# A change to a kernel

A Trainium2 kernel in raw Bass. Each change is traced through the code before it is run; then its result is given, and at the end why.

## The inputs

From the reference program:

~~~python
D_MODEL = 1024
BATCH = 1
SEQ = 256
DEPTH = 1
N_MEM = 256
EPS = 1e-6
NEG = -1e30
A_HEADS = 16
A_HEAD_DIM = 64
A_WIDTH = A_HEADS * A_HEAD_DIM
MOBA_BLOCK = 256
MOBA_TOPK = 3
MOBA_Q_CHUNK = 32
ROPE_THETA = 10000.0
B_HEADS = 8
B_KEY_DIM = 128
B_VAL_DIM = D_MODEL // B_HEADS
B_KEY_WIDTH = B_HEADS * B_KEY_DIM
B_VAL_WIDTH = B_HEADS * B_VAL_DIM
HGRN_CHUNK = 64
X_HEADS = 4
X_HEAD_DIM = D_MODEL // X_HEADS
FFN_HIDDEN = ((8 * D_MODEL + 3 * 256 - 1) // (3 * 256)) * 256
IN_WIDTHS = (A_WIDTH, A_WIDTH, A_WIDTH, B_KEY_WIDTH, B_KEY_WIDTH, B_VAL_WIDTH, B_VAL_WIDTH, D_MODEL, D_MODEL)
IN_WIDTH = A_WIDTH * 3 + B_KEY_WIDTH * 2 + B_VAL_WIDTH * 2 + D_MODEL * 2
DEPTH_2 = 2
N_MIXERS = 4
HEAD_DIM = 64
Q_BLOCK = 128
D_FF = 2816
NEG_2 = -1e30
FORCE = 1e9
NSA_HQ = 16
NSA_HKV = 4
CMP_BLOCK = 32
CMP_STRIDE = 16
CMP_HIDDEN = 256
SEL_BLOCK = 64
SEL_TOPK = 16
NSA_WINDOW = 512
NSA_IN = NSA_HQ * HEAD_DIM + 6 * NSA_HKV * HEAD_DIM + 3 * NSA_HQ
DIFF_H = 8
GDN_H = 8
def setup_inputs(seed=0):
    out = dict(first_inputs(seed))
    for name, value in second_inputs(seed + 1).items():
        if name != "x":
            out[name + "_2"] = value
    return out
def setup_inputs(seed=0):
    import zlib
    import numpy as np
    out = dict(_drawn_inputs(seed))
    spreads = {}
    factors = {'norm_mix_g': 3.833,
     'hgrn_norm_g': 5.602,
     'norm_x_g': 8.0,
     'norm_mem_g': 8.0,
     'norm_ffn_g': 2.885,
     'ffn1_norm_2': 4.095,
     'mix_norm_2': 2.791,
     'ffn2_norm_2': 5.061,
     'nsa_q_norm_2': 8.0,
     'nsa_k_norm_2': 8.0,
     'nsa_cmp_pos_2': 7.91,
     'diff_q_norm_2': 5.183,
     'diff_k_norm_2': 6.27,
     'diff_subln_2': 6.478}
    for name, (base, spread) in spreads.items():
        noise = np.random.default_rng([zlib.crc32(name.encode()), seed]).standard_normal(out[name].shape)
        drawn = base * np.exp(spread * noise) if base else spread * noise
        out[name] = __import__('jax').numpy.asarray(drawn.astype(out[name].dtype))
    for name, factor in factors.items():
        out[name] = (out[name] * factor).astype(out[name].dtype)
    return out
~~~

## The kernel

This version passes the check below. Parts that the changes do not touch are left out, as marked.

~~~python
import math
from contextlib import ExitStack
import numpy as np
import concourse.bass as bass
from concourse import mybir
D = 1024
S = 256
FF = 2816
EPS = 1e-6
NEG = -1e30
LAM_INIT = 0.8 - 0.6 * math.exp(-0.3 * 1)
PCOLS = {}
def _pcols():
    at = 0
    for name, n in (
        ("norm_mix_g", 8), ("hgrn_norm_g", 8), ("norm_x_g", 8), ("norm_mem_g", 8), ("norm_ffn_g", 8),
        ("ffn1_0", 8), ("ffn1_1", 8), ("mix_0", 8), ("mix_1", 8), ("ffn2_0", 8), ("ffn2_1", 8),
        ("lb0", 8), ("lb1", 8), ("nsa_q", 1), ("nsa_k0", 1), ("nsa_k1", 1), ("nsa_k2", 1),
        ("diff_q", 1), ("diff_k", 1), ("subln", 1), ("pos_k", 16), ("pos_v", 16),
    ):
        PCOLS[name] = (at, n)
        at += n
    return at
NPAR = _pcols()
CCOLS = {}
def _ccols():
    at = 0
    for name, n in (
        ("ident", 128), ("ones64", 128), ("ones128", 128), ("rot", 128), ("dist", 384), ("causal", 384),
        ("invf", 1), ("eps", 1), ("halfpi", 1), ("one", 128),
    ):
        CCOLS[name] = (at, n)
        at += n
    return at
NCON = _ccols()
NSLOPE = [float(np.float32(2.0) ** np.float32(-8.0 * (i + 1) / 16)) for i in range(16)]
DSLOPE = [float(np.float32(2.0) ** np.float32(-8.0 * (i + 1) / 8)) for i in range(8)]
HALVES = (64, 32, 16, 8, 4, 2, 1)
def constants():
    c = np.zeros((128, NCON), np.float32)
    def put(name, a):
        at, n = CCOLS[name]
        c[:, at:at + n] = a
# ... lines 44 to 63 left out
def compressed_constants():
    t = (np.arange(128)[:, None] + 128 * np.arange(2)[None, :]).reshape(128, 2, 1, 1)
    dc = t - (16 * np.arange(15) + 31).reshape(1, 1, 1, 15)
    sl = np.array(NSLOPE, np.float32).reshape(1, 1, 16, 1)
    bias = np.where(dc >= 0, -sl * dc, NEG).reshape(128, 480)
    mask = np.broadcast_to(dc >= 0, (128, 2, 16, 15)).reshape(128, 480)
    return np.ascontiguousarray(np.concatenate([bias, mask], 1).astype(np.float32))
def level_masks():
    s, t = np.arange(128)[:, None], np.arange(128)[None, :]
    m = [(s // (2 * h) == t // (2 * h)) & (s % (2 * h) < h) & (t % (2 * h) >= h) for h in HALVES]
    return np.stack(m + [s == t], 1).astype(np.float32)
def program(nc, A, out, probe=None):
# ... lines 76 to 78 left out
    i32 = mybir.dt.int32
    ALU = mybir.AluOpType
    ACT = mybir.ActivationFunctionType
    X = mybir.AxisListType.X
    add, sub, mult, amax = ALU.add, ALU.subtract, ALU.mult, ALU.max
    ctx = ExitStack()
    with ctx:
        def sb(name, shape, dt=f32):
            return ctx.enter_context(nc.sbuf_tensor(name, shape, dt))
        def sem(name):
            return ctx.enter_context(nc.semaphore(name))
        NRAW, NW = 3, 3
        RAW = sb("RAW", [128, NRAW, 2048])
        WH = sb("WH", [128, NW, 2048], f32r)
        WL = sb("WL", [128, NW, 2048], f32r)
        DGM = sb("DGM", [128, 2, 128])
        XR = sb("XR", [128, 2, 2048], f32r)
        H = sb("H", [128, 2, D])
        PAR = sb("PAR", [128, NPAR])
        CON = sb("CON", [128, NCON])
        MSK = sb("MSK", [128, 8, 128], u8)
        NSB = 4
        SB = sb("SB", [128, NSB, 384])
        NPT = 3
        PT = sb("PT", [128, NPT, 384])
        NTMP = 3
        TMP = sb("TMP", [128, NTMP, 512])
        STAT = sb("STAT", [128, 768])
        NA, NB = 4, 5
        FA = sb("FA", [128, NA * 2048])
        with nc.sbuf_tensor("XF", [128, 2, FF * 2], f32r) as XF:
            pass
        with nc.sbuf_tensor("XS", [128, 2, 2048], f32r) as XS:
            pass
        FB = sb("FB", [128, NB * 2048 + 1024 + 2048])
        EA = FB[:, NB * 2048:NB * 2048 + 3072]
        E0, F0 = EA[:, 0:1024], EA[:, 1024:3072]
        COS, SIN = E0[:, 0:256], E0[:, 256:512]
        BIA = E0[:, 0:768].rearrange("p (n c) -> p n c", n=2)
        SH = EA.rearrange("p (h c) -> p h c", c=384)
        banks = [ctx.enter_context(nc.psum_tensor(f"bank{i}", [128, 512], f32)) for i in range(8)]
# ... lines 120 to 124 left out
        plan = []
        def schedule(own, eng):
            count = dict.fromkeys(sems, 0)
            seen = {}
            def hold(waits):
                for w in waits:
                    if isinstance(w, list):
                        hold(w)
                    elif w is not None and seen.get(w[1], 0) < w[2]:
                        seen[w[1]] = w[2]
                        eng.wait_ge(w[0], w[2])
            def op(q, fn, *waits, sig=True):
                if sig:
                    count[q] += 1
                if q == own:
                    hold(waits)
                    ins = fn(eng)
                    if sig:
                        ins.then_inc(sems[q], 1)
                return (sems[q], q, count[q]) if sig else None
            def dma(q, fn, s, name, value, *waits):
                if q == own:
                    hold(waits)
                    fn(eng).then_inc(s, 16)
                return (s, name, value)
            def now():
                return [(sems[q], q, count[q]) for q in sems if count[q]]
            def pe(fn, *w, sig=False):
                return op("pe", fn, *w, sig=sig)
            def act(fn, *w):
                return op("act", fn, *w)
            def dve(fn, *w):
                return op("dve", fn, *w)
            def pool(fn, *w):
                return op("pool", fn, *w)
            stat_at = [0]
            def stat(n):
                a = stat_at[0]
                stat_at[0] += n
                assert stat_at[0] <= 768, "STAT"
                return STAT[:, a:a + n]
            def F(i):
                if i == 0:
                    return F0
                return FA[:, (i - 1) * 2048:i * 2048] if i <= NA else FB[:, (i - 1 - NA) * 2048:(i - NA) * 2048]
            def tiles(ap, t):
                return ap.rearrange("p (k t) -> p k t", t=t)
            def bc(ap, n, axis):
                u = ap.unsqueeze(axis)
                shape = list(u.shape)
                shape[axis] = n
                return u.to_broadcast(shape)
            def load_small(dst, src, q="sp"):
                return dma(q, lambda e: e.dma_start(dst[1], src), s_in[dst[0]], "in_" + dst[0], 16)
            t_x = load_small(("x", H[:, :, :]), A["x"].rearrange("(j p) d -> p j d", p=128))
            t_con = load_small(("con", CON[:, :]), A["con"], "act")
            t_par = load_small(("par", PAR[:, :]), A["par"], "act")
            def par(name, i=None):
                at, n = PCOLS[name]
                return PAR[:, at:at + n] if i is None else PAR[:, at + i:at + i + 1]
            def con(name):
                at, n = CCOLS[name]
                return CON[:, at:at + n]
# ... lines 188 to 194 left out
            def queue_loads():
                while wt["loaded"] < len(plan):
                    u = wt["loaded"]
                    if u >= NRAW and u - NRAW not in known:
                        return
                    src, n, whole = plan[u]
                    t_raw[u] = dma("sp", lambda e: e.dma_start(RAW[:, u % NRAW, 0:n], src), s_raw[u % NRAW], f"raw{u % NRAW}",
                                   16 * (u // NRAW + 1), raw_free[u % NRAW])
                    wt["loaded"] += 1
            def split_next():
                u = wt["split"]
                wt["split"] += 1
                src, n, whole = plan[u]
                raw = RAW[:, u % NRAW, 0:n]
                if whole:
                    parts[u] = (raw, t_raw[u], None)
                    return
                i = wt["slot"] % NW
                wt["slot"] += 1
                hi, lo = WH[:, i, 0:n], WL[:, i, 0:n]
                a = act(lambda e: e.activation(hi, raw, ACT.Copy), t_raw[u], part_free[i])
                d = (pool if u < 36 and u % 3 == 2 else dve)(lambda e: e.tensor_tensor(lo, raw, hi.bitcast(f32), sub), a)
                raw_free[u % NRAW] = d
                known.add(u)
                parts[u] = ((hi, lo), d, i)
            def load(src, n, whole=False):
                u = wt["asked"]
                wt["asked"] += 1
                if own is None:
                    plan.append((src, n, whole))
                    return (RAW[:, 0, 0:n] if whole else (WH[:, 0, 0:n], WL[:, 0, 0:n])), None, u
                while wt["split"] < min(u + NW, len(plan)):
                    queue_loads()
                    split_next()
                queue_loads()
                return parts[u][0], parts[u][1], u
            def used(u, tok):
                if own is None:
                    return
                if plan[u][2]:
                    raw_free[u % NRAW] = tok
                    known.add(u)
                else:
                    part_free[parts[u][2]] = tok
            bank_free = [[] for _ in range(8)]
            of_kind = {"main": (0, 1, 2), "open": (3,), "aux": (4, 5, 6, 7)}
            turn = dict.fromkeys(of_kind, 0)
            def bank(kind):
                i = of_kind[kind][turn[kind] % len(of_kind[kind])]
                turn[kind] += 1
                free, bank_free[i] = bank_free[i], []
                return i, banks[i], free
            def release(i, *toks):
                bank_free[i] = list(toks)
            def mm(o, l, r, start, stop, *w, sig=False):
                return pe(lambda e: e.matmul(o, l, r, start=start, stop=stop), *w, sig=sig)
            def mm2(o, l, r, start, stop, *w, sig=False):
                mm(o, l[0], r[0], start, False, *w)
                mm(o, l[0], r[1], False, False)
                return mm(o, l[1], r[0], False, stop, sig=sig)
            def at_k(x, k, a, n):
                return x[0][:, k, a:a + n], x[1][:, k, a:a + n]
            def wview(w, n=256):
                return [z.rearrange("p (k n) -> p k n", n=n) for z in w]
            def unit_T(src, x, t_x):
                w, tok, u = load(src, 2048)
                i, b, free = bank("main")
                w = wview(w)
                for m in range(2):
                    for k in range(8):
                        t = mm2(b[:, m * 256:m * 256 + 256], at_k(w, k, m * 128, 128), at_k(x, k, 0, 256), k == 0, k == 7,
                                tok, t_x, free, sig=(k == 7))
                used(u, t)
                return i, b, t
            def proj_T(src, c, x, t_x):
                return [unit_T(src[2 * c + n], x, t_x) for n in range(2)]
            def proj_N(src, c, x, t_x):
                res = [bank("main"), bank("main")]
                ts = [None, None]
                for n in range(2):
                    w, tok, u = load(src[2 * c + n], 2048)
                    w = wview(w)
                    for j, (i, b, free) in enumerate(res):
                        for k in range(8):
                            ts[j] = mm2(b[:, n * 256:n * 256 + 256], at_k(x, k, j * 128, 128), at_k(w, k, 0, 256), k == 0, k == 7,
                                        tok, t_x, free, sig=(k == 7))
                    used(u, ts[1])
                return [(i, b, t) for (i, b, free), t in zip(res, ts)]
            def two(buf):
                return tiles(buf[:, 0, :], 256), tiles(buf[:, 1, :], 256)
            def parts_of(src, t_src, buf, at_, n, free):
                hi, lo = buf[:, 0, at_:at_ + n], buf[:, 1, at_:at_ + n]
                a = act(lambda e: e.activation(hi, src, ACT.Copy), t_src, free)
                return dve(lambda e: e.tensor_tensor(lo, src, hi.bitcast(f32), sub), a, t_src, free)
            tmp_at = [0]
            tmp_free = [[] for _ in range(NTMP)]
            def tmp():
                i = tmp_at[0] % NTMP
                tmp_at[0] += 1
                return i, TMP[:, i, :], tmp_free[i]
            def rstd_of(ss, tok, n, scale):
                r = stat(n)
                a = act(lambda e: e.activation(r, ss, ACT.Ln, bias=eps, scale=scale), tok, t_con)
                return r, act(lambda e: e.activation(r, r, ACT.Exp, scale=-0.5), a)
            def norm_stats(src, t_src, junk, free):
# ... lines 300 to 315 left out
            def norm_T(src, t_src, g, xs_buf, buf, free):
                return turn_T(norm_rows(src, t_src, xs_buf, free), g, buf, free)
            def norm_rows(src, t_src, xs_buf, free, dg=None):
                r, tr = norm_stats(src, t_src, tiles(xs_buf, D), free)
                x = fr = None
                if dg is None:
                    x, q, fr = tmp()
                    dg = tiles(q[:, 0:256], 128)
                t_dg = [dve(lambda e, j=j: e.tensor_scalar(dg[:, j, :], ident, r[:, j:j + 1], None, mult), tr, fr) for j in range(2)]
                return src, x, dg, t_dg
# ... lines 326 to 349 left out
            def add_rows(res, n0, t_H, factor=1.0):
                toks = []
                for j, (i, b, t) in enumerate(res):
                    h = H[:, j, n0:n0 + 512]
                    if factor == 1.0:
                        ev = dve(lambda e, h=h, b=b: e.tensor_tensor(h, h, b[:, :], add), t, t_H)
                    else:
                        ev = dve(lambda e, h=h, b=b: e.scalar_tensor_tensor(h, b[:, :], factor, h, mult, add), t, t_H)
                    release(i, ev)
                    toks.append(ev)
                return toks
            def out_proj(w_src, x, t_x, t_H):
                toks = []
                for c in range(2):
                    toks += add_rows(proj_N(w_src, c, x, t_x), c * 512, t_H)
                return toks
            def ffn(g, w_in, w_out, t_H, factor, free):
                xT, t_xT = norm_T(H, t_H, g, F(0), XR, free)
                av = tiles(XF[:, 0, :], 256), tiles(XF[:, 1, :], 256)
                t_act = []
                for c in range(11):
                    ig, bg, tg = unit_T(w_in[c], xT, t_xT)
                    iu, bu, tu = unit_T(w_in[11 + c], xT, t_xT)
                    o = F(1)[:, c % 4 * 512:c % 4 * 512 + 512]
                    a = act(lambda e, o=o, bg=bg: e.activation(o, bg[:, :], ACT.Silu), tg, free, t_act[c - 4] if c >= 4 else None)
                    release(ig, a)
                    d = dve(lambda e, o=o, bu=bu: e.tensor_tensor(o, o, bu[:, :], mult), a, tu)
                    release(iu, d)
                    t_act.append(parts_of(o, d, XF, c * 512, 512, free))
                op("act", lambda e: e.preload_act_table_set("natural_log_exp_and_others"), sig=False)
                bs = [bank(x) for x in ("main", "main", "main", "open")]
                for c in range(11):
                    w, tok, u = load(w_out[c], 2048)
                    wv = wview(w, 1024)
                    for q, (i, b, fr) in enumerate(bs):
                        j, n = q % 2, q // 2
                        for k in range(2):
                            kk = 2 * c + k
                            t = mm2(b[:, :], at_k(av, kk, j * 128, 128), at_k(wv, k, n * 512, 512), kk == 0, kk == 21,
                                    tok, t_act[c], fr if kk == 0 else None, sig=(k == 1))
                        if c == 10:
                            bs[q] = (i, b, t)
                    used(u, t)
                return add_rows(bs[0:2], 0, t_H, factor) + add_rows(bs[2:4], 512, t_H, factor)
            sb_slots = [[SB[:, n, :], []] for n in range(NSB)]
            pt_free = [[] for _ in range(NPT)]
            def scores(m, slot, diag):
                i, b, fr = bank("aux")
                mm(b[:, 0:128], m["q"](0), m["k"][:, 0:128], True, True, fr, m["ready"])
                t = mm(b[:, 128:384], m["q"](1), m["k"], True, True, sig=True)
                s = slot[0]
                sc = m["scale"]
                bias, t_bias = m["bias"]()
                d = dve(lambda e: e.scalar_tensor_tensor(s, b[:, 0:384], sc, bias, mult, add), t, t_bias, slot[1])
                m.get("bias_used", lambda t: None)(d)
                release(i, d)
                st = stat(4)
                d0 = dve(lambda e: e.tensor_reduce(st[:, 0:1], s[:, 0:128], X, amax, negate=True), d)
                d1 = dve(lambda e: e.tensor_reduce(st[:, 1:2], s[:, 128:384], X, amax, negate=True), d)
                a0 = act(lambda e: e.activation(s[:, 0:128], s[:, 0:128], ACT.Exp, bias=st[:, 0:1], accum_out=st[:, 2:3]), d0)
                a1 = act(lambda e: e.activation(s[:, 128:384], s[:, 128:384], ACT.Exp, bias=st[:, 1:2], accum_out=st[:, 3:4]), d1)
                r = st[:, 2:4]
                d = dve(lambda e: e.reciprocal(r, r), a0, a1)
                if m.get("factor") is not None:
                    f, t_f = m["factor"]
                    d = dve(lambda e: e.tensor_tensor(r, r, f, mult), d, t_f)
                m["P"], m["slot"] = (s, [a0, a1]), slot
                if diag is not None:
                    m["D"] = diag
                    dg = tiles(diag[0], 128)
                    m["tD"] = [dve(lambda e, j=j: e.tensor_scalar(dg[:, j, :], ident, r[:, j:j + 1], None, mult), d, diag[1]) for j in range(2)]
                    return
                p0 = pool(lambda e: e.tensor_scalar(s[:, 0:128], s[:, 0:128], r[:, 0:1], None, mult), d)
                p1 = pool(lambda e: e.tensor_scalar(s[:, 128:384], s[:, 128:384], r[:, 1:2], None, mult), d)
                m["P"] = s, [p0, p1]
            xposed = [0]
            def turn_over(m):
                i, b, fr = bank("aux")
                ms = [m["minus"], m] if m.get("minus") is not None else [m]
                for c in range(3):
                    for n, mn in enumerate(ms):
                        s, t_s = mn["P"]
                        o = b[:, c * 128:c * 128 + 128]
                        if "D" in mn:
                            t = mm(o, s[:, c * 128:c * 128 + 128], mn["D"][0][:, (128 if c else 0):(256 if c else 128)],
                                   n == 0, n == len(ms) - 1, t_s, mn["tD"], fr, sig=(c == 2 and n == len(ms) - 1))
                        else:
                            t = pe(lambda e, c=c, o=o, s=s: e.transpose(o, s[:, c * 128:c * 128 + 128], ident),
                                   t_s, fr, sig=(c == 2))
                for mn in ms:
                    mn["slot"][1] = [t]
                    if "D" in mn:
                        mn["D"][1] = [t]
                n = xposed[0] % NPT
                xposed[0] += 1
                p = PT[:, n, :]
                a = act(lambda e: e.activation(p, b[:, 0:384], ACT.Copy), t, pt_free[n])
                release(i, a)
                m["PT"], m["pslot"] = (p, a), n
            def weigh(m, o, fr, start=True, stop=True):
                p, t = m["PT"]
                v = m["v"]
                mm(o, v(0), p[:, 0:256], start, False, t, fr, m["v_ready"])
                t = mm(o[:, 128:256], v(1), p[:, 256:384], False, stop, sig=True)
                pt_free[m["pslot"]] = [t]
                return t
            def head(buf, h):
                b = h % 2 * 64
                return tiles(buf, 256)[b:b + 64, h // 2, :]
            def attention(maps, done, slots=None, diags=None, lag=2):
                n = len(maps)
                slots = slots or sb_slots
                for i in range(n + lag + 2):
                    if i < n:
                        scores(maps[i], slots[i % len(slots)], diags[i % len(diags)] if diags else None)
                    if 0 <= i - lag < n and maps[i - lag].get("v") is not None:
                        turn_over(maps[i - lag])
                    if 0 <= i - lag - 1 < n and maps[i - lag - 1].get("v") is not None:
                        done(maps[i - lag - 1])
                    yield
            def pairs_out(put, kind):
                state = {}
                ends = []
                def done(m, first=True, last=True):
                    h = m["h"]
                    if first and h % 2 == 0:
                        state["b"] = bank(kind)
                    i, b, fr = state["b"]
                    rows = h % 2 * 64
                    t = weigh(m, b[rows:rows + 64, 0:256], fr, first, last)
                    if last and h % 2 == 1:
                        a = put(b[:, 0:256], t, h // 2)
                        release(i, a)
                        ends.append(a)
                    return t
                return done, ends, state
            behind = []
            def later(fn, unit=True):
                behind.append((fn, unit))
                while sum(x[1] for x in behind) > 1 or (behind and not behind[0][1]):
                    behind.pop(0)[0]()
            def flush():
                while behind:
                    behind.pop(0)[0]()
            def run(*gens):
                live = [g for g in gens]
                while live:
                    for g in list(live):
                        if next(g, "end") == "end":
                            live.remove(g)
            def rows_rstd(src, t_src, ones, dst, t_dst=None):
                n, q, fr = tmp()
                a = act(lambda e: e.activation(q, src, ACT.Square), t_src, fr)
                i, b, fr = bank("aux")
                t = mm(b[:, :], ones, q, True, True, a, fr, t_con, sig=True)
                tmp_free[n] = [t]
                a2 = act(lambda e: e.activation(dst, b[:, :], ACT.Ln, bias=eps), t, t_dst)
                release(i, a2)
                return a, act(lambda e: e.activation(dst, dst, ACT.Exp, scale=-0.5), a2)
            xT, t_xT = norm_T(H, t_x, "norm_mix_g", F(0), XR, None)
            x_rows = now()
            l0, l1, lb, oml = stat(8), stat(8), stat(8), stat(8)
            d = dve(lambda e: e.tensor_tensor(lb, par("lb0"), par("lb1"), amax), t_par)
            d0 = dve(lambda e: e.tensor_tensor(l0, par("lb0"), lb, sub), d)
            d1 = dve(lambda e: e.tensor_tensor(l1, par("lb1"), lb, sub), d)
            a0 = act(lambda e: e.activation(l0, l0, ACT.Exp), d0)
            a1 = act(lambda e: e.activation(l1, l1, ACT.Exp), d1)
            d = dve(lambda e: e.tensor_tensor(l1, l0, l1, add), a0, a1)
            d = dve(lambda e: e.reciprocal(l1, l1), d)
            d = dve(lambda e: e.tensor_tensor(lb, l0, l1, mult), d)
            t_lb = dve(lambda e: e.tensor_scalar(oml, lb, -1.0, 1.0, mult, add), d)
            QA, KA, VA, GA, BT, KB, IB, OG, QB = [F(i) for i in range(1, 10)]
            OA, GB = QA, H[:, :, :].rearrange("p j d -> p (j d)")
            rope_done, t_msk = [], []
            def tables():
                MSKF = GA[:, 0:1024].rearrange("p (n t) -> p n t", t=128)
                POSI = QA[:, 0:256].bitcast(i32)
                t_m = load_small(("msk", MSKF), A["msk"])
                t_pos = load_small(("pos", POSI), A["pos"])
                t_msk.append(dve(lambda e: e.tensor_copy(MSK[:, :, :], MSKF), t_m))
                ang, kk, rr = F(2)[:, 0:256], F(2)[:, 256:512], F(2)[:, 512:768]
                d = dve(lambda e: e.tensor_copy(ang, POSI), t_pos)
                d = dve(lambda e: e.tensor_scalar(ang, ang, con("invf"), None, mult), d, t_con)
                d = dve(lambda e: e.tensor_scalar(kk, ang, 1.0 / (2 * math.pi), 12582912.0, mult, add), d)
                d = dve(lambda e: e.tensor_scalar(kk, kk, 12582912.0, None, sub), d)
                c1 = 6.28125
                c2 = float(np.float32(round((2 * math.pi - c1) * 2 ** 19) / 2 ** 19))
                c3 = float(np.float32(2 * math.pi - c1 - c2))
                d = dve(lambda e: e.scalar_tensor_tensor(rr, kk, -c1, ang, mult, add), d)
                d = dve(lambda e: e.scalar_tensor_tensor(rr, kk, -c2, rr, mult, add), d)
                d = dve(lambda e: e.scalar_tensor_tensor(rr, kk, -c3, rr, mult, add), d)
                d = dve(lambda e: e.tensor_scalar(rr, rr, 3.141592, -3.141592, ALU.min, amax), d)
                d2 = dve(lambda e: e.scalar_tensor_tensor(ang, rr, -1.0, rr, mult, amax), d)
                t_sin = act(lambda e: e.activation(SIN, rr, ACT.Sin), d)
                t_cos = act(lambda e: e.activation(COS, ang, ACT.Sin, scale=-1.0, bias=con("halfpi")), d2)
                op("act", lambda e: e.preload_act_table_set("natural_log_exp_and_others"), sig=False)
                rope_done.extend([t_sin, t_cos])
            def sigmoid(dst, src, t_src, scale=1.0, free=None):
                a = act(lambda e: e.activation(dst, src, ACT.Exp, scale=-1.0), t_src, free)
                a2 = act(lambda e: e.activation(dst, dst, ACT.Ln, bias=con("one")[:, 0:1]), a, t_con)
                return a, act(lambda e: e.activation(dst, dst, ACT.Exp, scale=-1.0), a2)
            ready = {}
            def w_in_chunks():
                def half(buf, at_):
                    return buf[:, at_:at_ + 512]
                def group(name, c0, post):
                    ends = []
                    for c in range(2):
                        for n in range(2):
                            res = unit_T(A["w_in"][2 * (c0 + c) + n], xT, t_xT)
                            later(lambda res=res, at_=c * 1024 + n * 512: ends.extend(post(at_, *res)))
                        yield
                    later(lambda: ready.update({name: ends}), False)
# ... lines 563 to 577 left out
                def post_q(at_, i, b, t):
                    o = half(QB, at_)
                    a, dd = sigmoid(o, b[:, :], t)
                    dd = dve(lambda e: e.scalar_tensor_tensor(o, b[:, :], 128.0 ** -0.5, o, mult, mult), dd)
                    release(i, dd)
                    return [dd]
# ... lines 584 to 598 left out
                def post_gate(buf, silu, free=None):
                    def post(at_, i, b, t):
                        o = half(buf, at_)
                        a, dd = sigmoid(o, b[:, :], t, free=free)
                        if silu:
                            dd = dve(lambda e: e.tensor_tensor(o, o, b[:, :], mult), dd)
                            release(i, dd)
                        else:
                            release(i, a)
                        return [dd]
                    return post
                def values(name, c0, buf):
                    ends = []
                    for c in range(2):
                        for j, (i, b, t) in enumerate(proj_N(A["w_in"], c0 + c, xT, t_xT)):
                            o = tiles(buf, D)[:, j, c * 512:c * 512 + 512]
                            a = act(lambda e, o=o, b=b: e.activation(o, b[:, :], ACT.Copy), t)
                            release(i, a)
                            ends.append(a)
                        yield
                    ready[name] = ends
                yield from group("b", 8, post_f)
                yield from group("qb", 6, post_q)
                tables()
                yield from group("qa", 0, post_rope(QA))
                yield from group("ka", 2, post_rope(KA))
                flush()
                yield from values("va", 4, VA)
                yield from values("ib", 10, IB)
                yield from group("og", 12, post_gate(OG, True))
                while "levels" not in ready:
                    yield
                yield from group("ga", 14, post_gate(GA, False, ready["levels"]))
                yield from group("gb", 16, post_gate(GB, False, ready["levels"]))
                flush()
                ready["x_free"] = now()
            OUT_A = {}
            def moba():
                while "va" not in ready:
                    yield
                maps = []
                for h in range(16):
                    maps.append(dict(
                        h=h, q=lambda j, h=h: head(QA, h)[:, j * 128:j * 128 + 128], k=head(KA, h),
                        bias=lambda: (con("causal"), t_con), scale=0.125, ready=ready["qa"] + ready["ka"],
                        v=lambda s, h=h: tiles(VA, D)[:, s, h * 64:h * 64 + 64], v_ready=ready["va"]))
                done, ends, _ = pairs_out(lambda src, t, n: dve(lambda e: e.tensor_copy(tiles(OA, 256)[:, n, :], src), t), "open")
# ... lines 646 to 648 left out
            def hgrn():
# ... lines 650 to 655 left out
                def products(QK, toks, mask, lhs, rhs, free):
# ... lines 657 to 670 left out
                    return ends
                products(None, base, 7, KB, QB, None)
                yield
                pair = (GA, GB)
                free = [t_msk, [t_msk, x_rows]]
                def prepare(lv):
                    hs, QK, fr = HALVES[lv], pair[lv % 2], free[lv % 2]
                    v = "p (g two s) -> p g two s"
                    q4, b4, k4, o4 = [z.rearrange(v, two=2, s=hs) for z in (QB, BT, KB, QK)]
                    bm = b4[:, :, 0, hs - 1:hs].to_broadcast([128, 1024 // hs, hs])
                    dd = dve(lambda e: e.tensor_tensor(o4[:, :, 1, :], b4[:, :, 1, :], bm, sub), base, fr)
                    pp = pool(lambda e: e.tensor_tensor(o4[:, :, 0, :], bm, b4[:, :, 0, :], sub), base, fr)
                    a = act(lambda e: e.activation(QK, QK, ACT.Exp), dd, pp)
                    dd = dve(lambda e: e.tensor_tensor(o4[:, :, 1, :], o4[:, :, 1, :], q4[:, :, 1, :], mult), a)
                    pp = pool(lambda e: e.tensor_tensor(o4[:, :, 0, :], o4[:, :, 0, :], k4[:, :, 0, :], mult), a)
                    return QK, [dd, pp]
                made = prepare(0)
                yield
                for lv in range(len(HALVES)):
                    QK, toks = made
                    if lv + 1 < len(HALVES):
                        made = prepare(lv + 1)
                    free[lv % 2] = products(QK, toks, lv, QK, QK, None)
                    yield
                QK = GB
                b3, o3, q3, k3 = [z.rearrange("p (h b c) -> p h b c", h=8, b=2) for z in (BT, QK, QB, KB)]
                end = b3[:, :, 0, 127:128].to_broadcast([128, 8, 128])
                fr = free[1]
                pp = pool(lambda e: e.tensor_tensor(o3[:, :, 0, :], end, b3[:, :, 0, :], sub), base, fr)
                a1 = act(lambda e: e.activation(o3[:, :, 1, :], b3[:, :, 1, :], ACT.Exp), base, fr)
                a0 = act(lambda e: e.activation(o3[:, :, 0, :], o3[:, :, 0, :], ACT.Exp), pp)
                dd = dve(lambda e: e.tensor_tensor(o3[:, :, 1, :], o3[:, :, 1, :], q3[:, :, 1, :], mult), a1)
                pp = pool(lambda e: e.tensor_tensor(o3[:, :, 0, :], o3[:, :, 0, :], k3[:, :, 0, :], mult), a0)
                for g in range(2):
                    i, b, fr = bank("aux")
# ... lines 706 to 719 left out
                OB = F(2)
# ... lines 721 to 779 left out
            KX, VX, QX = F(7), F(8), F(1)
# ... lines 781 to 802 left out
            PX, PXT = tiles(F(4), 512), tiles(F(9), 512)
# ... lines 804 to 846 left out
            FG = F(4)[:, 0:1024]
# ... lines 848 to 856 left out
            def head_norm(res, o, gcol, half_free, fr):
                i, b, t = res
                n, r, f2 = tmp()
                a, tr = rows_rstd(b[:, :], t, ones64, r, f2)
                dd = dve(lambda e: e.scalar_tensor_tensor(o, b[:, :], gcol, r, mult, mult), tr, fr, t_par)
                release(i, dd)
                tmp_free[n] = [dd]
                return dd
            free = now()
            xT, t_xT = norm_T(H, t_H, "mix_0", F(0), XR, free)
            QN, KDUP, VN, CMP, BLK = F(1), F(2), F(3), F(4), F(5)
# ... lines 868 to 872 left out
            def post_c(n, i, b, t):
                cv = tiles(CMP[:, n * 1024:n * 1024 + 1024], 256)
                bv = tiles(b[:, :], 256)
                es = []
                for h in range(4):
                    src = bv[h % 2 * 64:h % 2 * 64 + 64, h // 2, :]
                    es.append(act(lambda e, cv=cv, h=h, src=src: e.activation(cv[0:64, h, :], src, ACT.Copy), t, free))
                    es.append(act(lambda e, cv=cv, h=h, src=src: e.activation(cv[64:128, h, 0:255], src[:, 1:256], ACT.Copy), t, free))
                release(i, es[-1])
                t_c.append(es)
# ... lines 883 to 898 left out
            def values(n):
                i, b, fr = bank("main")
                w, tok, u = load(A["nsa_w_in"][7 + 2 * n], 2048)
                w = wview(w)
                for j in range(2):
                    for k in range(8):
                        t = mm2(b[:, j * 256:j * 256 + 256], at_k(xT, k, j * 128, 128), at_k(w, k, 0, 256), k == 0, k == 7,
                                tok, fr, sig=(k == 7))
                used(u, t)
                a = act(lambda e, n=n, b=b: e.activation(vn[n], tiles(b[:, :], 256), ACT.Copy), t, free)
                release(i, a)
                t_v.append(a)
            gates = stat(96)
            def gate():
                w, tok, u = load(A["nsa_gate"], 384)
                w = wview(w, 48)
                i, b, fr = bank("main")
                for j in range(2):
                    for k in range(8):
                        t = mm2(b[:, j * 48:j * 48 + 48], at_k(xT, k, j * 128, 128), at_k(w, k, 0, 48), k == 0, k == 7, tok, fr, sig=(k == 7))
                used(u, t)
                a, t_gate = sigmoid(gates, b[:, 0:96], t)
                release(i, a)
                return t_gate
# ... lines 923 to 943 left out
            KC = F(6)[:, 0:64]
            VC = F(6)[:, 64:320].rearrange("p (h d) -> p h d", d=64)
            HID = F(6)[:, 320:576].rearrange("p (k h n) -> p k h n", k=2, n=32)
            def compression():
# ... lines 948 to 951 left out
                for n in range(2):
# ... lines 953 to 1011 left out
                    else:
                        HR = F(9)[:, 1024:2048].rearrange("p (k h g n) -> p k h g n", k=2, h=4, n=32)
# ... lines 1014 to 1020 left out
                PC = F(7).rearrange("p (j h n) -> p j h n", j=2, h=32)[:, :, 0:16, :]
# ... lines 1022 to 1068 left out
            PCT = tiles(F(9)[:, 0:1024], 256)
# ... lines 1070 to 1079 left out
                    def make_bias(h=h, made=made):
                        if not made:
                            x = BIA[:, h % 2, :]
                            made["t"] = pool(lambda e: e.tensor_scalar(x, con("dist"), -NSLOPE[h], None, mult), bia_free[h % 2])
                        return BIA[:, h % 2, :], made["t"]
                    def bias_done(t, h=h):
                        bia_free[h % 2] = [t]
# ... lines 1087 to 1092 left out
                def done(m):
                    h, hk, g = m["h"], m["h"] // 4, m["h"] % 4
                    if m["n"] == 0:
                        if h % 2 == 0:
                            state["b"] = bank("main")
                        i, b, fr = state["b"]
                        rows = h % 2 * 64
                        mm(b[rows:rows + 64, 0:256], VC[g * 32:g * 32 + 32, hk, :], PCT[g * 32:g * 32 + 32, hk, :], True, False, fr, *state_n["cmp"])
                    done0(m, False, m["n"] == 1)
# ... lines 1102 to 1122 left out
            QD, KD, VD, OD = F(1), F(2), F(3), F(4)
# ... lines 1124 to 1152 left out
                def make_bias(h=h, made=made):
                    if not made:
                        x = BIA[:, h % 2, :]
                        made["t"] = pool(lambda e: e.tensor_scalar(x, con("dist"), -DSLOPE[h], None, mult), bia_free[h % 2])
                    return BIA[:, h % 2, :], made["t"]
                def bias_done(t, h=h):
                    bia_free[h % 2] = [t]
# ... lines 1160 to 1197 left out
        def _(e):
            schedule("sp", e)
        @block.gpsimd
        def _(e):
            schedule("pool", e)
        @block.scalar
        def _(e):
            schedule("act", e)
        @block.vector
        def _(e):
            schedule("dve", e)
        @block.tensor
        def _(e):
            schedule("pe", e)
def layout(i):
    def a(n):
        return np.asarray(i[n])
    def cols(w, n=256):
        k, m = w.shape
        return np.ascontiguousarray(w.reshape(k // 128, 128, m // n, n).transpose(2, 1, 0, 3)).reshape(m // n, 128, -1)
    def rows(w):
        return np.ascontiguousarray(w.reshape(11, 2, 128, D).transpose(0, 2, 1, 3)).reshape(11, 128, 2 * D)
    def col(v):
        return v.reshape(-1, 128).T
    def twice(v):
        return np.concatenate([v, v]).reshape(128, 1)
    def posed(p):
        return p.reshape(16, 2, 64).transpose(1, 2, 0).reshape(128, 16)
# ... lines 1226 to 1255 left out
def kernel(**inputs):
    import concourse.bacc as bacc
    from concourse.bass_utils import run_bass_kernel_spmd
    nc = bacc.Bacc("TRN2", target_bir_lowering=False, num_devices=1)
    arrays = layout(inputs)
    A = {n: nc.dram_tensor(f"in_{n}", v.shape, mybir.dt.from_np(v.dtype), kind="ExternalInput").ap() for n, v in arrays.items()}
    out = nc.dram_tensor("out", (S, D), mybir.dt.float32, kind="ExternalOutput").ap()
    program(nc, A, out)
    r = run_bass_kernel_spmd(nc, [{f"in_{n}": v for n, v in arrays.items()}], core_ids=[0])
    return r.results[0]["out"].reshape(1, S, D)
~~~

## The check

Each version is built for the chip and then run in the instruction-level simulator with its race detector on. The run must end, and the outputs must be finite and agree with the reference within bounds. A version can fail by a data race, a semaphore race, a deadlock, NaN or inf, wrong values, a read of memory that it has not written, or a refusal by the build. The simulator fills memory that was never written with NaN and refuses most reads of bytes that still belong to an earlier tile.

## Change 1, to the kernel above

~~~diff
--- before.py
+++ after.py
@@ -256,6 +256,8 @@
                 return x[0][:, k, a:a + n], x[1][:, k, a:a + n]
             def wview(w, n=256):
                 return [z.rearrange("p (k n) -> p k n", n=n) for z in w]
+            def tok_of(t_x, k):
+                return t_x[k * len(t_x) // 8] if isinstance(t_x, list) and len(t_x) in (4, 8) else t_x
             def unit_T(src, x, t_x):
                 w, tok, u = load(src, 2048)
                 i, b, free = bank("main")
@@ -263,7 +265,7 @@
                 for m in range(2):
                     for k in range(8):
                         t = mm2(b[:, m * 256:m * 256 + 256], at_k(w, k, m * 128, 128), at_k(x, k, 0, 256), k == 0, k == 7,
-                                tok, t_x, free, sig=(k == 7))
+                                tok, tok_of(t_x, k), free, sig=(k == 7))
                 used(u, t)
                 return i, b, t
             def proj_T(src, c, x, t_x):
@@ -277,7 +279,7 @@
                     for j, (i, b, free) in enumerate(res):
                         for k in range(8):
                             ts[j] = mm2(b[:, n * 256:n * 256 + 256], at_k(x, k, j * 128, 128), at_k(w, k, 0, 256), k == 0, k == 7,
-                                        tok, t_x, free, sig=(k == 7))
+                                        tok, tok_of(t_x, k), free, sig=(k == 7))
                     used(u, ts[1])
                 return [(i, b, t) for (i, b, free), t in zip(res, ts)]
             def two(buf):
@@ -378,18 +380,20 @@
                     t_act.append(parts_of(o, d, XF, c * 512, 512, free))
                 op("act", lambda e: e.preload_act_table_set("natural_log_exp_and_others"), sig=False)
                 bs = [bank(x) for x in ("main", "main", "main", "open")]
-                for c in range(11):
-                    w, tok, u = load(w_out[c], 2048)
-                    wv = wview(w, 1024)
+                for cs in [(c,) for c in range(9)] + [(9, 10)]:
+                    ws = [load(w_out[c], 2048) for c in cs]
                     for q, (i, b, fr) in enumerate(bs):
                         j, n = q % 2, q // 2
-                        for k in range(2):
-                            kk = 2 * c + k
-                            t = mm2(b[:, :], at_k(av, kk, j * 128, 128), at_k(wv, k, n * 512, 512), kk == 0, kk == 21,
-                                    tok, t_act[c], fr if kk == 0 else None, sig=(k == 1))
+                        for c, (w, tok, u) in zip(cs, ws):
+                            wv = wview(w, 1024)
+                            for k in range(2):
+                                kk = 2 * c + k
+                                t = mm2(b[:, :], at_k(av, kk, j * 128, 128), at_k(wv, k, n * 512, 512), kk == 0, kk == 21,
+                                        tok, t_act[c], fr if kk == 0 else None, sig=(k == 1))
                         if c == 10:
                             bs[q] = (i, b, t)
-                    used(u, t)
+                    for w, tok, u in ws:
+                        used(u, t)
                 return add_rows(bs[0:2], 0, t_H, factor) + add_rows(bs[2:4], 512, t_H, factor)
             sb_slots = [[SB[:, n, :], []] for n in range(NSB)]
             pt_free = [[] for _ in range(NPT)]
@@ -408,12 +412,14 @@
                 d1 = dve(lambda e: e.tensor_reduce(st[:, 1:2], s[:, 128:384], X, amax, negate=True), d)
                 a0 = act(lambda e: e.activation(s[:, 0:128], s[:, 0:128], ACT.Exp, bias=st[:, 0:1], accum_out=st[:, 2:3]), d0)
                 a1 = act(lambda e: e.activation(s[:, 128:384], s[:, 128:384], ACT.Exp, bias=st[:, 1:2], accum_out=st[:, 3:4]), d1)
-                r = st[:, 2:4]
+                m["P"], m["slot"], m["sums"], m["diag"] = (s, [a0, a1]), slot, st[:, 2:4], diag
+            def settle(m):
+                r, diag = m["sums"], m["diag"]
+                s, (a0, a1) = m["P"]
                 d = dve(lambda e: e.reciprocal(r, r), a0, a1)
                 if m.get("factor") is not None:
                     f, t_f = m["factor"]
                     d = dve(lambda e: e.tensor_tensor(r, r, f, mult), d, t_f)
-                m["P"], m["slot"] = (s, [a0, a1]), slot
                 if diag is not None:
                     m["D"] = diag
                     dg = tiles(diag[0], 128)
@@ -462,6 +468,8 @@
                 for i in range(n + lag + 2):
                     if i < n:
                         scores(maps[i], slots[i % len(slots)], diags[i % len(diags)] if diags else None)
+                    if 0 <= i - 1 < n:
+                        settle(maps[i - 1])
                     if 0 <= i - lag < n and maps[i - lag].get("v") is not None:
                         turn_over(maps[i - lag])
                     if 0 <= i - lag - 1 < n and maps[i - lag - 1].get("v") is not None:
@@ -522,10 +530,9 @@
             OA, GB = QA, H[:, :, :].rearrange("p j d -> p (j d)")
             rope_done, t_msk = [], []
             def tables():
+                t_m, t_pos = ready["small"]
                 MSKF = GA[:, 0:1024].rearrange("p (n t) -> p n t", t=128)
                 POSI = QA[:, 0:256].bitcast(i32)
-                t_m = load_small(("msk", MSKF), A["msk"])
-                t_pos = load_small(("pos", POSI), A["pos"])
                 t_msk.append(dve(lambda e: e.tensor_copy(MSK[:, :, :], MSKF), t_m))
                 ang, kk, rr = F(2)[:, 0:256], F(2)[:, 256:512], F(2)[:, 512:768]
                 d = dve(lambda e: e.tensor_copy(ang, POSI), t_pos)
@@ -617,6 +624,8 @@
                             ends.append(a)
                         yield
                     ready[name] = ends
+                ready["small"] = [load_small(("msk", GA[:, 0:1024].rearrange("p (n t) -> p n t", t=128)), A["msk"]),
+                                  load_small(("pos", QA[:, 0:256].bitcast(i32)), A["pos"])]
                 yield from group("b", 8, post_f)
                 yield from group("qb", 6, post_q)
                 tables()
@@ -679,7 +688,7 @@
                     q4, b4, k4, o4 = [z.rearrange(v, two=2, s=hs) for z in (QB, BT, KB, QK)]
                     bm = b4[:, :, 0, hs - 1:hs].to_broadcast([128, 1024 // hs, hs])
                     dd = dve(lambda e: e.tensor_tensor(o4[:, :, 1, :], b4[:, :, 1, :], bm, sub), base, fr)
-                    pp = pool(lambda e: e.tensor_tensor(o4[:, :, 0, :], bm, b4[:, :, 0, :], sub), base, fr)
+                    pp = dve(lambda e: e.tensor_tensor(o4[:, :, 0, :], bm, b4[:, :, 0, :], sub), base, fr)
                     a = act(lambda e: e.activation(QK, QK, ACT.Exp), dd, pp)
                     dd = dve(lambda e: e.tensor_tensor(o4[:, :, 1, :], o4[:, :, 1, :], q4[:, :, 1, :], mult), a)
                     pp = pool(lambda e: e.tensor_tensor(o4[:, :, 0, :], o4[:, :, 0, :], k4[:, :, 0, :], mult), a)
~~~

### Trace

1. Hunks in order.
   - `tok_of` is new. It picks one token of a list of 4 or 8 by `k`. `unit_T` and `proj_N` now wait on it instead of all of `t_x` (buffers such as XR).
   - `ffn` second half: the 11 chunks of `w_out` become nine single chunks plus a pair (9, 10). Both `load` calls of the pair come before either `used`. This touches RAW, WH, WL (3 slots each) and the four accumulating banks.
   - `scores` is cut in two. The reciprocal, factor, diagonal and pool scaling move to `settle`, which is called one trip later. This touches SB, STAT and the diag slots.
   - `tables`: the DMAs of `msk` into GA and `pos` into QA move to the start of `w_in_chunks`.
   - `prepare`: one subtraction moves from pool to dve.

2. `tok_of`. With 4 tokens, k = 0..7 gives indices 0,0,1,1,2,2,3,3. With 8 tokens it gives 0..7. Could a later reader with no `t_x` wait lose its cover? `values(n)` in the second layer passes only `tok, fr`. A preceding `unit_T` still meets every index by k = 7, and `seen` records those waits on the PE queue, so that reader stays covered. Does entry g of the list really describe tiles 2g and 2g+1? That is set in `turn_T`, which is left out. For attention outputs, `pairs_out` appends one end per head pair in order of `h // 2`, which matches k. Nothing printed contradicts the mapping.

3. `ffn`, bookkeeping first. `load` runs `while wt["split"] < min(u + NW, len(plan))` with NW = 3. `split_next` takes `i = wt["slot"] % NW` and writes `hi` in WH slot i by act after `t_raw[u], part_free[i]`. The dve or pool write of `lo` follows that act. `part_free[i]` is set only in `used`.
   Single-chunk trip, with u the unit of c = 0: `load(u)` brings split to u+3, so units u, u+1 and u+2 are split. Unit u+2 goes into the slot of u-1. `used(u-1, ...)` has already been called, so `part_free` holds the token of the last PE read of u-1. This is exactly tight. Middle trip, c = 5: the same count, unit u+2 over the slot of c = 4, which is released.

4. Last trip, `cs = (9, 10)`. Call the unit of c = 9 U, and its slot s. `load(w_out[9])` brings split to U+3: U in s, U+1 in s+1, U+2 in s+2 (mod 3). Then `load(w_out[10])` runs with u = U+1, before `used(U, ...)`. The bound is U+4, so unit U+3 is split as well. If U+2 and U+3 are ordinary units, U+3 takes the slot (s+3) % 3 = s, which is where U lives. `part_free[s]` at that moment still holds the token of unit U-3, that is the c = 6 matmuls.

5. Does the raw side block it? `queue_loads` for U+3 tests `u - NRAW not in known`, which asks for U. U entered `known` at its own split, so the DMA is queued, waiting on `raw_free`, the dve or pool token of U's `lo`. That token says the RAW bytes were read. It says nothing about PE reading WH or WL.

6. What orders act's write of WH slot s for U+3 against PE's reads of it for c = 9? Act waits for the raw DMA of U+3 and the c = 6 PE count. PE waits for `tok` of U and `t_act[9]`, both of which lie before the write. The later `tok` of U+1 is also before it. `used(U, t)` comes after the `for q` loop and feeds only the next split into s, unit U+6. No semaphore wait makes the act write follow the c = 9 matmuls. The dve or pool write of WL slot s depends only on that act write and is equally free. The engines run their own streams and meet only through semaphores, as the Trainium skill's architecture page states, so issue position on two queues gives no order.

7. Can the clause `min(u + NW, len(plan))` or a `whole` unit save every call? At the last `ffn` the plan may end at U+1, and then nothing is overwritten. The parameters name `ffn1_0`, `ffn2_0`, `ffn1_1` and `ffn2_1`, so several calls are followed by more work. What follows such a call is a projection through `unit_T` (for example `w_in[0]` and `w_in[11]` of a next ffn, or the mixer's `nsa_w_in` units after `norm_T(... "mix_0" ...)`). `unit_T` calls `load(src, 2048)` with `whole` False. Units U+2 and U+3 are therefore ordinary there, and they use slots.

8. Could this be a deadlock instead? The act split of U+3 needs only c = 6 and the DMA. PE needs only units already split. No cycle appears.

9. `settle`. Order inside trip i is scores(i), settle(i-1), turn_over(i-lag). With lag 2, map 0 is scored at i = 0, settled at 1 and turned over at 2. The last map n-1 is settled at i = n, which is inside `range(n + lag + 2)`. Is SB reuse still safe? Slot i % 4 is rewritten at trip i, and map i-4 was turned over at trip i-2, which set `slot[1]`. `diag[1]` is read one trip later than before, so it can only be fresher. `m["P"]` holds `(s, [a0, a1])` and unpacks correctly. No fault is found at the printed lag.

10. `ready["small"]`. The two DMAs carry no waits, as they did at their old place. GA and QA are F(4) and F(1). `post_q` writes only QB, and `norm_T` at the start uses F(0) and XR. The scratch of `post_f` is left out. The `tensor_copy` readers still wait on `t_m` and `t_pos`. `ready` receives "small" before `tables()` runs, so the lookup succeeds.

11. `prepare`. Both halves of `o4` are now subtracted on dve, in disjoint elements, from `b4` inputs in SBUF, which is legal. Act waits for `dd, pp`, now both dve counts, so the dependency holds.

12. Weighing. The slot overrun of steps 4 to 6 is present on any non-final `ffn` call and does not depend on timing to be unordered. A race detector should report act writing WH (or dve writing WL) against PE reads. If timing is unlucky the numbers would also be wrong, but the missing order is met first. The hidden mapping in `turn_T` is only a possibility, and of the same kind. The forecast is a data race on the split-weight slots.

Verdict before the run: it fails with a data race (chance of passing: 4 in 100).

### Result

The version failed with a data race.

~~~text
RaceCondition: Single-core race (core 0)
WRITE(WH) without proper synchronization with prior op READ(WH) which is PE instruction #4747, but this WRITE is only synchronized with PE instructions through #4732.
Prior Instruction I-10263 :  PE Matmult out=[dt.float32@bank0_set:[[512, 128], [1, 512]]] in=[dt.float32r@WH_set+4096:[[6144, 128], [1, 512]], dt.float32r@XF_set+10368:[[11264, 128], [1, 128]]] start_tensor_calc=False stop_tensor_calc=False tile_size=(128, 128) tile_position=(0, 0) 
Current Instruction I-1597 : ACT Activation wait:S[s_raw2]>=528 out=[dt.float32r@WH_set+4096:[[6144, 128], [1, 2048]]] in=[dt.float32@RAW_set+4096:[[6144, 128], [1, 2048]], 0, 1, 0] func=ActivationFunctionType.Copy  update:S[s_act]++1
~~~

## Trying a fix

Steps 4 to 6 found it. `s_raw2` at 528 is 16 * 33, so the ACT write splits unit 98 into WH slot 2 (offset 4096). The PE read uses XF offset 10368 = 5632 + 18 * 256 + 128: chunk 9, j = 1. A repair must split nothing further until both units are used.

~~~diff
--- before.py
+++ after.py
@@ -218,5 +218,5 @@
                 known.add(u)
                 parts[u] = ((hi, lo), d, i)
-            def load(src, n, whole=False):
+            def load(src, n, whole=False, held=0):
                 u = wt["asked"]
                 wt["asked"] += 1
@@ -224,5 +224,5 @@
                     plan.append((src, n, whole))
                     return (RAW[:, 0, 0:n] if whole else (WH[:, 0, 0:n], WL[:, 0, 0:n])), None, u
-                while wt["split"] < min(u + NW, len(plan)):
+                while wt["split"] < min(u + NW - held, len(plan)):
                     queue_loads()
                     split_next()
@@ -382,5 +382,5 @@
                 bs = [bank(x) for x in ("main", "main", "main", "open")]
                 for cs in [(c,) for c in range(9)] + [(9, 10)]:
-                    ws = [load(w_out[c], 2048) for c in cs]
+                    ws = [load(w_out[c], 2048, held=n) for n, c in enumerate(cs)]
                     for q, (i, b, fr) in enumerate(bs):
                         j, n = q % 2, q // 2
~~~

For the pair's second load the bound becomes the first unit plus 3, which the first load already reached, so nothing is split over a held slot. The next load splits two units, after both `used` calls have set `part_free`. Slots and memory totals stay the same, and the unit being returned is already split. The remaining risk is a fault further on, in left-out callers of `tok_of` or `settle` in the second layer. Chance of passing: 85 in 100.

The patched version passed the check.

The pass confirms that bounding the second `load` of the pair removes the reported race; nothing was run on a chip. This cures the fault and keeps the change, giving up only the split of a fourth unit while two are held. "must split nothing further" is too strong: a fourth slot of WH and WL would also meet the rule, if it fits and the lookahead stays at three units. Raising `NW` alone would not do, because `NW` sets the slot count and the bound together, and unit U+4 would then be split over U. No other printed loop holds two units. The other hunks passed together, none tested alone.

## Why change 1 failed

The deciding rule is in the code: a slot may be rewritten only behind its last reader's token, and `part_free` receives that token only in `used`. Before change 1 `used` followed each single load, so the lookahead of NW = 3 always met a released slot. The Trainium skill's architecture page says engines synchronise only through semaphores, so a chip could multiply with overwritten weights (not run).

The trace in hindsight. The forecast was right, and step 4 decided it, with step 6 showing the missing wait. Step 6, "Act waits for the raw DMA of U+3 and the c = 6 PE count", is false as act's bound: c = 6 is only the slot token. Act had already waited for c = 8 when it split U+2, and #4732 is that bound. Step 8, "needs only c = 6 and the DMA", has the same error; its finding of no cycle stands. Step 6 also says that `used(U, t)` feeds the split of U+6. That split comes with the load of U+4, after `used` for U+3 has replaced the token of slot s, so no split into slot s waits on the token of U. The same token `t` also goes to slot s+1 through `used` for U+1, and the split of U+4 waits on it there, too late for the write of U+3. Step 7 inferred the units after an `ffn` from left-out call lines; the result confirms that an overwriting unit follows at least one call. The doubt about `turn_T` rested on left-out lines. The patched version keeps `tok_of`, `settle`, the early small loads and the dve subtraction, so it settles those for the check only.

To carry over. When a change holds several ring units at once before releasing any, recompute the prefetch bound for each load call and check that the slot it refills already has its last reader's token.
